# A change to a kernel

A Trainium2 kernel in raw Bass. Each change is traced through the code before it is run; then its result is given, and at the end why.

## The inputs

From the reference program:

~~~python
D_MODEL = 1024
BATCH = 1
SEQ = 256
DEPTH = 1
HEAD_DIM = 64
SWA_HEADS = 8
SWA_KV_HEADS = 2
SWA_WINDOW = 128
SWA_BLOCK = 128
MOBA_HEADS = 8
MOBA_BLOCK = 256
MOBA_TOPK = 3
MOBA_Q_CHUNK = 16
N_EXPERTS = 64
TOP_K = 8
N_GROUPS = 8
TOPK_GROUPS = 4
EXPERT_FF = 256
SHARED_FF = 256
ROUTED_SCALE = 2.5
DISPATCH_BLOCK = 128
DEEPNORM_ALPHA = (2.0 * DEPTH) ** 0.25
DEEPNORM_BETA = (8.0 * DEPTH) ** -0.25
LN_EPS = 1e-5
NEG_INF = -1e30
SWA_Q_W = SWA_HEADS * HEAD_DIM
SWA_KV_W = SWA_KV_HEADS * HEAD_DIM
MOBA_W = MOBA_HEADS * HEAD_DIM
IN_COLS = SWA_Q_W + 2 * SWA_KV_W + 3 * MOBA_W + 2 * D_MODEL
kernel_name = "hybrid_swa_moba_gated_moe_deepnorm"
F32 = jnp.float32
_drawn_inputs = setup_inputs
def setup_inputs(seed: int = 0) -> dict:
    key = jax.random.key(seed)
    ks = jax.random.split(key, 18)
    D, L, E, F = D_MODEL, DEPTH, N_EXPERTS, EXPERT_FF
    nrm = jax.random.normal
    col_scale = np.ones((IN_COLS,), np.float32)
    va0 = SWA_Q_W + SWA_KV_W
    col_scale[va0:va0 + SWA_KV_W] = DEEPNORM_BETA
    vb0 = SWA_Q_W + 2 * SWA_KV_W + 2 * MOBA_W
    col_scale[vb0:vb0 + MOBA_W] = DEEPNORM_BETA
    return {
        "x": nrm(ks[0], (BATCH, SEQ, D), F32),
        "w_in": nrm(ks[1], (L, D, IN_COLS), F32) * (D ** -0.5) * jnp.asarray(col_scale),
        "swa_sinks": nrm(ks[2], (L, SWA_HEADS), F32) * 0.5,
        "w_branch_swa": nrm(ks[3], (L, SWA_Q_W, D), F32) * (SWA_Q_W ** -0.5) * DEEPNORM_BETA,
        "w_branch_moba": nrm(ks[4], (L, MOBA_W, D), F32) * (MOBA_W ** -0.5) * DEEPNORM_BETA,
        "w_out": nrm(ks[5], (L, D, D), F32) * (D ** -0.5) * DEEPNORM_BETA,
        "ln1_g": 1.0 + 0.05 * nrm(ks[6], (L, D), F32),
        "ln1_b": 0.02 * nrm(ks[7], (L, D), F32),
        "w_router": nrm(ks[8], (L, D, E), F32) * (D ** -0.5),
        "router_bias": 0.01 * nrm(ks[9], (L, E), F32),
        "w_exp_gate": nrm(ks[10], (L, E, D, F), F32) * (D ** -0.5) * DEEPNORM_BETA,
        "w_exp_up": nrm(ks[11], (L, E, D, F), F32) * (D ** -0.5) * DEEPNORM_BETA,
        "w_exp_down": nrm(ks[12], (L, E, F, D), F32) * (F ** -0.5) * DEEPNORM_BETA,
        "w_sh_gate": nrm(ks[13], (L, D, SHARED_FF), F32) * (D ** -0.5) * DEEPNORM_BETA,
        "w_sh_up": nrm(ks[14], (L, D, SHARED_FF), F32) * (D ** -0.5) * DEEPNORM_BETA,
        "w_sh_down": nrm(ks[15], (L, SHARED_FF, D), F32) * (SHARED_FF ** -0.5) * DEEPNORM_BETA,
        "ln2_g": 1.0 + 0.05 * nrm(ks[16], (L, D), F32),
        "ln2_b": 0.02 * nrm(ks[17], (L, D), F32),
    }
def setup_inputs(seed=0):
    import zlib
    import numpy as np
    out = dict(_drawn_inputs(seed))
    spreads = {}
    factors = {'swa_sinks': 8.0, 'router_bias': 2.677, 'ln2_b': 2.881}
    for name, (base, spread) in spreads.items():
        noise = np.random.default_rng([zlib.crc32(name.encode()), seed]).standard_normal(out[name].shape)
        drawn = base * np.exp(spread * noise) if base else spread * noise
        out[name] = __import__('jax').numpy.asarray(drawn.astype(out[name].dtype))
    for name, factor in factors.items():
        out[name] = (out[name] * factor).astype(out[name].dtype)
    return out
~~~

## The kernel

This version passes the check below. Parts that the changes do not touch are left out, as marked.

~~~python
from contextlib import ExitStack
import concourse.bass as bass
from concourse import mybir
F32 = mybir.dt.float32
F32R = mybir.dt.float32r
BF16 = mybir.dt.bfloat16
I32 = mybir.dt.int32
ALU = mybir.AluOpType
ACT = mybir.ActivationFunctionType
AX_X = mybir.AxisListType.X
P = 128
SEQ = 256
TILES = SEQ // P
D = 1024
KC = D // P
# ... lines 16 to 18 left out
N_EXPERTS = 64
N_GROUPS = 8
PER_GROUP = N_EXPERTS // N_GROUPS
# ... lines 22 to 27 left out
BIG = 3e38
IN_COLS = 4352
CHUNK = 768
N_CHUNKS = -(-IN_COLS // CHUNK)
K_COL = 512
GATE_COL = 2304
RING = 6
SLOT = 3 * KC * FF
W_UP = KC * FF
W_DOWN = 2 * KC * FF
SLOTS = 64
PAIRS = N_EXPERTS // 2
ROUNDS = SEQ // SLOTS
# ... lines 41 to 47 stand in the diff
ATT_SCALE = HEAD_DIM ** -0.5
QKV_UNITS = 16
GATE_UNITS = 2 * D // P
UNITS = QKV_UNITS + GATE_UNITS
FIRST_OF_CHUNK = (1, 2, 6, 12, 16, 22, 28)
def heads_of(pair):
    if pair < SWA_PAIRS:
# ... lines 55 to 60 stand in the diff
    return "act", QKV_UNITS // 2 + unit - QKV_UNITS + 1
def block_program(nc, x, w_in, swa_sinks, w_branch_swa, w_branch_moba, w_out, ln1_g, ln1_b, w_router, router_bias,
                  w_exp_gate, w_exp_up, w_exp_down, w_sh_gate, w_sh_up, w_sh_down, ln2_g, ln2_b, out):
    with ExitStack() as ctx:
        def sem(name):
            return ctx.enter_context(nc.semaphore(name))
        bank = [ctx.enter_context(nc.psum_tensor(f"bank{i}", [P, 512], F32)) for i in range(8)]
        ring_at, h_at = 0, RING * SLOT
        const_at = h_at + TILES * D
        gates_at = const_at + 896
        work_at = gates_at + GATE_UNITS * SEQ
        sbuf_base = -(-nc.sbuf_base // 32) * 32
        sbuf_end = nc.sbuf_usable_end
        def at(name, offset, shape, dt=F32):
            n = mybir.dt.size(dt)
            for s in shape:
                n *= s
            assert sbuf_base + 4 * offset + n <= sbuf_end, name
            return nc.alloc_sbuf_tensor_at(name, [P, *shape], dt, offset=sbuf_base + 4 * offset)
        ring = at("ring", ring_at, [RING, SLOT])
        h_sb = at("h_sb", h_at, [TILES, D])
        ident = at("ident", const_at, [P])
        before = at("before", const_at + 128, [P], BF16)
        ones = at("ones", const_at + 192, [P], BF16)
        place_ids = at("place_ids", const_at + 256, [SLOTS])
        wr_sb = at("wr_sb", const_at + 320, [KC, N_EXPERTS])
        bias_r = at("bias_r", const_at + 832, [N_EXPERTS])[:, :]
        gates = at("gates", gates_at, [GATE_UNITS, SEQ])
        tables = at("tables", gates_at, [GATE_UNITS * SEQ])
        att = at("att", work_at, [HEAD_PAIRS, SEQ])
        q_swa, q_moba = att[:, 0:SWA_PAIRS, :], att[:, SWA_PAIRS:HEAD_PAIRS, :]
        k_swa = at("k_swa", work_at + 2048, [SEQ])[:, :]
        v_swa = at("v_swa", work_at + 2304, [TILES, P])[:, :, :]
        k_moba = at("k_moba", work_at + 2560, [4, SEQ])
        v_moba = at("v_moba", work_at + 3584, [TILES, 512])
        prob = at("prob", work_at + 4608, [2, 2, 384])
        hT = at("hT", work_at + 6144, [KC, SEQ])
        dist_swa = at("dist_swa", work_at + 8192, [384])
        dist_moba = at("dist_moba", work_at + 8576, [384])
        xT = at("xT", work_at + 2560, [KC, SEQ])
        xT_lo = at("xT_lo", work_at + 6144, [KC, SEQ], F32R)
        xT_hi = at("xT_hi", gates_at, [KC, SEQ], F32R)
        xT_hi_kept = at("xT_hi_kept", ring_at + SLOT + 4 * D, [KC, SEQ], F32R)
        chunk_lo = [at(f"chunk_lo{c}", ring_at + c * SLOT, [SLOT], F32R) for c in range(N_CHUNKS)]
        w_hi = [at(f"w_hi{i}", gates_at + KC * SEQ + i * D, [KC, P], F32R) for i in range(2)]
        w_hi += [at("w_hi2", ring_at + (RING - 1) * SLOT + W_DOWN, [KC, P], F32R)]
        w_hi_gate = [at(f"w_hi_gate{i}", ring_at + 2 * (i // 2) * SLOT + (4 + i % 2) * D, [KC, P], F32R) for i in range(4)]
        w_hi_v = [at("w_hi_v0", ring_at + 4 * D, [KC, SEQ], F32R), at("w_hi_v1", gates_at + KC * SEQ, [KC, SEQ], F32R)]
        q_lo = [at("q_lo0", work_at + 1024, [KC, P], F32R), at("q_lo1", work_at + 4608, [KC, P], F32R)]
        SLOT_3 = ring_at + 3 * SLOT
        att_lo = at("att_lo", work_at, [HEAD_PAIRS, SEQ], F32R)
        att_hi = at("att_hi", SLOT_3 + 2 * D, [HEAD_PAIRS, SEQ], F32R)
        mix_lo = at("mix_lo", gates_at, [KC, SEQ], F32R)
        mix_hi = at("mix_hi", gates_at + KC * SEQ, [KC, SEQ], F32R)
        branch_hi_at = [SLOT_3 + 4 * D, SLOT_3 + 5 * D, ring_at + 4 * D, ring_at + 5 * D, ring_at + SLOT + 4 * D, ring_at + SLOT + 5 * D]
        branch_hi = [at(f"branch_hi{i}", a, [KC, P], F32R) for i, a in enumerate(branch_hi_at)]
        out_hi_at = [work_at + 6144, work_at + 7168, work_at + 4608, SLOT_3 + 4 * D, SLOT_3 + 5 * D]
        out_hi = [at(f"out_hi{i}", a, [D], F32R) for i, a in enumerate(out_hi_at)]
        ln1_gb = at("ln1_gb", work_at + 2560, [2, D])
        sh_silu = at("sh_silu", work_at + 3072, [2, SEQ])
        sh_hidT = at("sh_hidT", work_at + 3584, [2, SEQ])
        h_part = [at(f"h_part{i}", work_at + 1024 * i, [TILES, D], BF16) for i in range(3)]
        y_top = at("y_top", work_at + 3072, [D], F32R)
        y_rest = at("y_rest", work_at + 4096, [D], F32R)
        choiceT = [at(f"choiceT{i}", work_at + 5120 + 256 * i, [SEQ], F32R) for i in range(3)]
        choose = [at(f"choose{i}", work_at + 5888 + 128 * i, [TILES, P], BF16) for i in range(3)]
        choose_w = [at(f"choose_w{i}", work_at + 6272 + 256 * i, [TILES, P]) for i in range(3)]
        xg = at("xg", work_at + 7040, [KC, P])
        silu_sb = at("silu_sb", work_at + 8064, [FF])
        hid = at("hid", work_at + 8320, [FF])
        hidT = at("hidT", work_at + 8576, [FF])
        choice_wT = at("choice_wT", work_at + 8832, [SEQ])
        def piece(base, at, shape):
            n = 1
            for s in shape:
                n *= s
            v = base[:, at:at + n]
            if len(shape) == 2:
                v = v.rearrange("p (a b) -> p a b", b=shape[1])
            if len(shape) == 3:
                v = v.rearrange("p (a b c) -> p a b c", b=shape[1], c=shape[2])
            return v
# ... lines 143 to 151 left out
        W66 = N_EXPERTS + EXTRA
        r_exp = piece(tables, 0, (TILES, N_EXPERTS))
        r_one = piece(tables, 128, (TILES, N_EXPERTS))
        score = piece(tables, 256, (TILES, N_EXPERTS))
        biased = piece(tables, 384, (TILES, N_EXPERTS))
# ... lines 157 to 163 left out
        masked = piece(tables, 768, (TILES, N_EXPERTS))
        expert_top = piece(tables, 896, (TILES, 8))
        expert_marked = piece(tables, 912, (TILES, N_EXPERTS))
# ... lines 167 to 171 left out
        masked_sum = piece(tables, 1088, (TILES, N_EXPERTS))
        chosen = piece(tables, 1280, (TILES * N_EXPERTS // 2,)).bitcast(BF16).rearrange("p (t e) -> p t e", t=TILES)
# ... lines 174 to 176 left out
        h_rem = piece(tables, 1792, (TILES, D))
        ln_tables = at("ln_tables", work_at + 8192, [64])
        ln_stats = piece(ln_tables, 0, (TILES, 12))
        ln_mv = piece(ln_tables, 24, (TILES, 2))
        ln_rstd = piece(ln_tables, 28, (TILES, 1))
# ... lines 182 to 185 left out
        ln2_gb = piece(ring[:, RING - 2, :], 0, (2, D))
# ... lines 187 to 196 left out
        pool_step, const_ready = sem("pool_step"), sem("const_ready")
# ... lines 198 to 204 left out
        gate_sum, gate_ready = sem("gate_sum"), sem("gate_ready")
# ... lines 206 to 210 left out
        branch_done, w_out_done = sem("branch_done"), sem("w_out_done")
        ln_var_ready, ln_root_ready, ln_rstd_ready, ln_norm = sem("ln_var_ready"), sem("ln_root_ready"), sem("ln_rstd_ready"), sem("ln_norm")
        ln_dve, ln_pool = sem("ln_dve"), sem("ln_pool")
        h_turned, hT_act, hT_dve = sem("h_turned"), sem("hT_act"), sem("hT_dve")
        logits_done, logit_exp = sem("logits_done"), sem("logit_exp")
        chosen_ready, lines_done, over_ready = sem("chosen_ready"), sem("lines_done"), sem("over_ready")
        shared_gu, shared_silu, shared_hid, shared_done = sem("shared_gu"), sem("shared_silu"), sem("shared_hid"), sem("shared_done")
        choose_ready, choose_w_ready = sem("choose_ready"), sem("choose_w_ready")
# ... lines 219 to 224 left out
        R_LO, R_HI, R_GU, R_T = bank[0], bank[1], bank[2], bank[3]
        acc = [bank[4], bank[5], bank[6], bank[7]]
        w_out_bank = [bank[0], bank[1], bank[6], bank[7]]
        def static_zero(*counts):
            return all(isinstance(c, int) for c in counts) and sum(counts) == 0
# ... lines 230 to 242 left out
        def unit_outputs():
            res = []
            for u in range(QKV_UNITS):
                b = bank[u % 2]
# ... lines 247 to 256 left out
                else:
                    half = slice(256 * (u - 14), 256 * (u - 13))
                    res.append((v_moba[:, :, half], b[:, :].rearrange("p (t n) -> p t n", t=TILES)))
            return res
        def unit_weights(u):
            if 2 <= u < 6:
                w, _ = chunk_view(0)
                w = w[:, :, 0:K_COL].rearrange("p k (g h d) -> p k g h d", g=2, h=SWA_PAIRS)[:, :, :, u - 2, :]
# ... lines 265 to 300 left out
        def branch_weights(b, j):
            cols = slice(j * P, (j + 1) * P)
            return (ring[:, b, 0:4 * D].rearrange("p (c n) -> p c n", c=4)[:, :, cols],
                    chunk_lo[b][:, 0:4 * D].rearrange("p (c n) -> p c n", c=4)[:, :, cols])
        def out_weights(k):
            slot, row = (2, k) if k < 6 else (3, k - 6)
            return ring[:, slot, row * D:(row + 1) * D], chunk_lo[slot][:, row * D:(row + 1) * D]
# ... lines 308 to 310 left out
        def _(sp):
# ... lines 312 to 326 left out
            sp.dma_start(h_sb[:, 0, :], x[0, 0:P, :]).then_inc(x_in[0], 16)
            w_in_v = w_in[0].rearrange("(k p) n -> p k n", p=P)
            for c in range(N_CHUNKS):
                v, w = chunk_view(c)
                if c == 0:
                    for cols, loaded in ((slice(K_COL, w), kv_swa_in), (slice(0, K_COL), w_in_in[0])):
                        sp.dma_start(v[:, :, cols], w_in_v[:, :, cols]).then_inc(loaded, 16)
# ... lines 334 to 336 left out
            b0 = ring[:, 0, 0:4 * D].rearrange("p (c n) -> p c n", c=4)
# ... lines 338 to 340 left out
            sp.dma_start(ring[:, 1, 0:4 * D].rearrange("p (c n) -> p c n", c=4),
# ... lines 342 to 344 left out
            sp.dma_start(ring[:, 2, 0:4 * D].rearrange("p (k n) -> p k n", k=4), w_out_v[:, 0:4]).then_inc(w_out_in[0], 16)
            sp.wait_ge(proj_done, QKV_UNITS + 6)
            sp.dma_start(ring[:, 3, 0:2 * D].rearrange("p (k n) -> p k n", k=2), w_out_v[:, 6:8]).then_inc(w_out_in[1], 16)
# ... lines 348 to 351 left out
            sp.wait_ge(att_ready, HEAD_PAIRS)
            sp.wait_ge(proj_done, UNITS)
            sp.dma_start(ring[:, 2, 4 * D:6 * D].rearrange("p (k n) -> p k n", k=2), w_out_v[:, 4:6]).then_inc(w_out_in[2], 16)
# ... lines 355 to 360 left out
            sp.wait_ge(w_out_done, 2)
# ... lines 362 to 386 left out
            for t in range(TILES):
                sp.wait_ge(ln_dve, TILES + t + 1)
                sp.wait_ge(ln_pool, TILES + t + 1)
                sp.dma_start(out[0, t * P:(t + 1) * P, :], h_sb[:, t, :]).then_inc(out_done, 16)
            sp.wait_ge(out_done, 16 * TILES)
        @block.gpsimd
        def _(pool):
            n = 0
            def step(ins):
                nonlocal n
                n += 1
                ins.then_inc(pool_step, 1)
                pool.wait_ge(pool_step, n)
            step(pool.memset(ident[:, :], 0.0))
            pool.affine_select(out=ident[:, :], in_=ident[:, :], compare_op=ALU.not_equal, fill=1.0,
                               base=0, pattern=[[-1, P]], channel_multiplier=1).then_inc(const_ready, 1)
# ... lines 403 to 411 left out
            step(pool.memset(ones[:, :], 1.0))
            step(pool.affine_select(out=before[:, :], in_=ones[:, :], compare_op=ALU.is_gt, fill=0.0,
                                    base=0, pattern=[[1, P]], channel_multiplier=-1))
            pool.iota(place_ids[:, :], [[1, SLOTS]], base=1, channel_multiplier=0,
                      allow_small_or_imprecise_dtypes=True).then_inc(const_ready, 1)
# ... lines 417 to 428 left out
            for pr in range(HEAD_PAIRS):
                if pr < HEAD_PAIRS - 2:
                    split_lo(pool, QKV_UNITS + 2 * pr + 4)
                pool.wait_ge(proj_act, QKV_UNITS // 2 + 2 * pr + 2)
                g = gates[:, 2 * pr:2 * pr + 2, :]
                pool.tensor_scalar(g, g, 1.0, None, ALU.add).then_inc(gate_sum, 1)
                if pr < HEAD_PAIRS - 2:
                    split_lo(pool, QKV_UNITS + 2 * pr + 5)
                else:
                    split_branch_lo(pr - (HEAD_PAIRS - 2))
                if pr == HEAD_PAIRS - 2:
                    pool.wait_ge(att_hi_ready, 1)
                    a = slice(0, SWA_PAIRS)
                    pool.tensor_tensor(att_lo[:, a, :], att[:, a, :], att_hi[:, a, :].bitcast(F32), ALU.subtract).then_inc(att_lo_pool, 1)
            for j in range(2, KC):
                split_branch_lo(j)
            for k in range(KC):
                pool.wait_ge(out_hi_ready, k + 1)
                w, lo = out_weights(k)
                pool.tensor_tensor(lo, w, out_hi[OUT_PLACE[k]][:, :].bitcast(F32), ALU.subtract).then_inc(out_lo_ready, 1)
# ... lines 449 to 458 stand in the diff
                    pool.wait_ge(rem_ready, 1)
                    pool.wait_ge(part_ready, 2)
                    pool.tensor_tensor(h_part[2][:, :, :], h_rem, h_part[1][:, :, :], ALU.subtract).then_inc(part_ready, 1)
        @block.scalar
        def _(act):
            act.dma_start(h_sb[:, 1, :], x[0, P:2 * P, :]).then_inc(x_in[1], 16)
            act.dma_start(sinks, swa_sinks[0:1, :].partition_broadcast(P)).then_inc(sinks_in, 16)
            act.dma_start(bias_r, router_bias[0:1, :].partition_broadcast(P)).then_inc(bias_in, 16)
            act.dma_start(wr_sb[:, :, :], w_router[0].rearrange("(k p) e -> p k e", p=P)).then_inc(router_in, 16)
            for t in range(TILES):
                act.wait_ge(x_turned, 2 * t + 1)
                act.activation(xT[:, 0:4, t * P:(t + 1) * P], bank[4 + 2 * t][:, :].rearrange("p (k n) -> p k n", k=4),
                               ACT.Copy).then_inc(xT_act, 1)
            for t in range(TILES):
                for g in range(2):
                    if g == 1:
                        act.wait_ge(xT_dve, t + 1)
                    act.activation(xT_hi[:, 4 * g:4 * g + 4, t * P:(t + 1) * P],
                                   bank[4 + 2 * t + g][:, :].rearrange("p (k n) -> p k n", k=4), ACT.Copy).then_inc(xT_hi_ready, 1)
# ... lines 478 to 487 left out
            def exponentials(pr):
                for h in range(2):
                    i = 2 * pr + h
                    act.wait_ge(max_done, i + 1)
                    for part, cols in enumerate((slice(0, 256), slice(256, 384))):
                        p_ap = prob[:, pr % 2, h, cols]
                        last = act.activation(p_ap, p_ap, ACT.Exp, bias=neg_max[:, i, part:part + 1], scale=ATT_SCALE,
                                              accum_out=row_sum[:, i, part:part + 1])
                    if pr < SWA_PAIRS:
# ... lines 497 to 499 left out
            def gate_exp(g):
                act.wait_ge(proj_done, QKV_UNITS + g + 1)
                act.activation(gates[:, g, :], bank[g % 2][:, 0:SEQ], ACT.Exp, scale=-1.0).then_inc(proj_act, 1)
            def take_att(pr):
                att = q_swa[:, pr, :] if pr < SWA_PAIRS else q_moba[:, pr - SWA_PAIRS, :]
                act.wait_ge(pv_done, pr + 1)
                act.activation(att, bank[4][:, 0:SEQ], ACT.Copy).then_inc(att_ready, 1)
            def split_att_hi(first, end):
                act.wait_ge(att_ready, end)
                act.wait_ge(proj_done, QKV_UNITS + 6)
                act.activation(att_hi[:, first:end, :], att[:, first:end, :], ACT.Copy).then_inc(att_hi_ready, 1)
# ... lines 511 to 522 left out
            def split_out_hi(k):
                if k == 0:
                    act.wait_ge(w_out_in[0], 16)
                elif k == 2:
                    act.wait_ge(prob_turned, 2 * HEAD_PAIRS)
# ... lines 528 to 537 left out
            for pr in range(HEAD_PAIRS):
                gate_exp(2 * pr)
                if pr >= 1:
                    take_att(pr - 1)
                if pr < HEAD_PAIRS - 2:
                    split_hi(act, QKV_UNITS + 2 * pr + 4)
                if pr < HEAD_PAIRS - 1:
                    exponentials(pr + 1)
                gate_exp(2 * pr + 1)
                for h in range(2):
                    act.wait_ge(prob_turned, 2 * pr + h + 1)
                    if pr >= 2:
                        act.wait_ge(pv_done, pr - 1)
                    act.activation(probT[:, pr % 2, h, :], bank[5 + h][:, 0:384], ACT.Copy).then_inc(probT_ready, 1)
                if pr < HEAD_PAIRS - 2:
                    split_hi(act, QKV_UNITS + 2 * pr + 5)
# ... lines 554 to 561 stand in the diff
                split_branch_hi(j)
            for j in range(KC):
                if j in (1, 2):
                    split_branch_hi(5 + j)
                if j in (3, 4, 5):
                    split_out_hi(j - 3)
                act.wait_ge(mixed, j + 1)
                act.activation(mix_hi[:, j, :], gates[:, j, :], ACT.Copy).then_inc(mix_hi_ready, 1)
            for k in range(3, KC):
                split_out_hi(k)
            def load_table(function):
                act.activation(unused, ident[:, 0:1], function)
            def root(l, t):
                act.wait_ge(ln_var_ready, l * TILES + t + 1)
                act.activation(ln_root[:, t, :], ln_var[:, t, :], ACT.Sqrt).then_inc(ln_root_ready, 1)
            def take_turned_h(t, g):
                act.wait_ge(h_turned, 2 * t + g + 1)
                act.activation(hT[:, 4 * g:4 * g + 4, t * P:(t + 1) * P],
# ... lines 580 to 586 stand in the diff
            root(0, 0)
            centre(0, 0)
            take_turned_h(0, 0)
            take_turned_h(0, 1)
            root(0, 1)
            centre(0, 1)
            load_table(ACT.Exp)
            take_turned_h(1, 0)
            act.wait_ge(ln_dve, TILES)
            act.wait_ge(ln_pool, TILES)
            act.activation(h_part[0][:, :, :], h_sb[:, :, :], ACT.Copy).then_inc(part_ready, 1)
            act.wait_ge(logits_done, 1)
            act.activation(r_exp, bank[0][:, 0:2 * P].rearrange("p (t e) -> p t e", t=TILES)[:, :, 0:N_EXPERTS],
# ... lines 600 to 602 left out
            for c in range(2):
                act.wait_ge(shared_gu, c + 1)
                act.activation(sh_silu[:, c, :], bank[4 + 2 * c][:, 0:SEQ], ACT.Silu).then_inc(shared_silu, 1)
# ... lines 606 to 608 left out
            def take_turned(p, j, rnd, what):
# ... lines 610 to 612 left out
                if "choice" in what:
                    if not static_zero(p + 1, rnd):
# ... lines 615 to 617 left out
            def pair(p, j, rnd, last):
                act.wait_ge(gate_up_done, rnd * PAIRS + p + 1)
                if not static_zero(p, rnd):
                    act.wait_ge(hid_ready, rnd * PAIRS + p)
                act.activation(silu_sb[:, :], R_GU[:, 0:FF], ACT.Silu).then_inc(silu_done, 1)
                if static_zero(p, rnd):
# ... lines 624 to 649 left out
        def _(dve):
            n = 0
            def step(ins):
                nonlocal n
                n += 1
                ins.then_inc(dve_step, 1)
                dve.wait_ge(dve_step, n)
            for t in range(TILES):
                dve.wait_ge(x_turned, 2 * t + 2)
                dve.tensor_copy(xT[:, 4:8, t * P:(t + 1) * P],
                                bank[5 + 2 * t][:, :].rearrange("p (k n) -> p k n", k=4)).then_inc(xT_dve, 1)
            units = unit_outputs()
            for t in range(TILES):
                for g in range(2):
# ... lines 664 to 666 left out
                    v = (slice(None), slice(4 * g, 4 * g + 4), slice(t * P, (t + 1) * P))
# ... lines 668 to 679 left out
            step(dve.tensor_scalar(sinks8, sinks, 1.0 / ATT_SCALE, None, ALU.mult))
            dve.wait_ge(const_ready, 2)
            parts = (slice(0, 256), slice(256, 384))
            def bias(pr):
                dist = dist_swa if pr < SWA_PAIRS else dist_moba
                for h, (slope, head) in enumerate(heads_of(pr)):
# ... lines 686 to 690 left out
                    dve.scalar_tensor_tensor(out=p_ap, in0=dist[:, :], scalar=SLOPES[slope] / ATT_SCALE,
                                             in1=bank[2 + h][:, 0:384], op0=ALU.mult, op1=ALU.add).then_inc(biased_done, 1)
                    dve.wait_ge(biased_done, i + 1)
                    for part, cols in enumerate(parts):
                        last = dve.tensor_reduce(row_max[:, i, part:part + 1], p_ap[:, cols], AX_X, ALU.max)
                    step(last)
                    if pr < SWA_PAIRS:
                        dve.tensor_scalar(neg_max[:, i, :], row_max[:, i, :], sinks8[:, head:head + 1], -ATT_SCALE,
                                          ALU.max, ALU.mult).then_inc(max_done, 1)
                    else:
                        dve.tensor_scalar(neg_max[:, i, :], row_max[:, i, :], -ATT_SCALE, None, ALU.mult).then_inc(max_done, 1)
            def divide(pr):
                for h in range(2):
                    i = 2 * pr + h
                    dve.wait_ge(exp_done, i + 1)
                    if pr < SWA_PAIRS:
                        step(dve.tensor_tensor(row_sum[:, i, :], row_sum[:, i, :], sink_exp[:, i, :], ALU.add))
                    step(dve.reciprocal(inv_sum[:, i, :], row_sum[:, i, :]))
                    for part, cols in enumerate(parts):
                        p_ap = prob[:, pr % 2, h, cols]
                        last = dve.tensor_scalar(p_ap, p_ap, inv_sum[:, i, part:part + 1], None, ALU.mult)
                    last.then_inc(prob_ready, 1)
            def sigmoid(pr):
                dve.wait_ge(gate_sum, pr + 1)
                g = gates[:, 2 * pr:2 * pr + 2, :]
                dve.reciprocal(g, g).then_inc(gate_ready, 1)
            bias(0)
            for pr in range(HEAD_PAIRS):
                divide(pr)
                if pr < HEAD_PAIRS - 1:
                    bias(pr + 1)
                if pr >= 1:
                    sigmoid(pr - 1)
# ... lines 724 to 735 stand in the diff
                    last = dve.tensor_tensor(g, g, bank[2 + 2 * (j % 2) + b][:, 0:SEQ], ALU.mult)
                step(last)
# ... lines 738 to 743 stand in the diff
                    dve.wait_ge(banks_done, t + 1)
                    for half in range(2):
                        cols = slice(512 * half, 512 * half + 512)
                        last = dve.scalar_tensor_tensor(out=h_sb[:, t, cols], in0=h_sb[:, t, cols], scalar=ALPHA,
                                                        in1=banks[2 * t + half][:, :], op0=ALU.mult, op1=ALU.add)
                    step(last)
                    for half in range(2):
                        last = dve.bn_stats(ln_stats[:, t, 6 * half:6 * half + 6], h_sb[:, t, 512 * half:512 * half + 512])
                    step(last)
                    step(dve.bn_aggr(ln_mv[:, t, :], ln_stats[:, t, :]))
# ... lines 754 to 767 stand in the diff
            dve.memset(group_pick, -BIG)
            dve.memset(weight, 0.0)
            step(dve.memset(place, 0.0))
            dve.wait_ge(h_turned, 2 * TILES)
            dve.tensor_copy(hT[:, 4:8, P:SEQ], bank[5][:, :].rearrange("p (k n) -> p k n", k=4)).then_inc(hT_dve, 1)
            dve.wait_ge(logit_exp, 1)
            step(dve.tensor_scalar(r_one, r_exp, 1.0, None, ALU.add))
            step(dve.reciprocal(score, r_one))
            dve.wait_ge(bias_in, 16)
            step(dve.tensor_tensor(biased, score, bias_r.unsqueeze(1).to_broadcast([P, TILES, N_EXPERTS]), ALU.add))
            groups = biased.rearrange("p t (g e) -> p (t g) e", e=PER_GROUP)
            for g in range(TILES * N_GROUPS):
# ... lines 780 to 782 left out
            step(dve.tensor_tensor(group_sum[:, :, 0:N_GROUPS], top2[:, :, :, 0], top2[:, :, :, 1], ALU.add))
# ... lines 784 to 793 left out
            step(dve.tensor_scalar(group_off, group_on, -NEG_INF, NEG_INF, ALU.mult, ALU.add))
# ... lines 795 to 797 left out
            step(dve.tensor_tensor(masked_g, groups, group_on.to_broadcast(spread), ALU.mult))
            step(dve.tensor_tensor(masked_sum_g, masked_g, group_off.to_broadcast(spread), ALU.add))
            for t in range(TILES):
                last = dve.max(expert_top[:, t, :], masked_sum[:, t, :])
            step(last)
            for t in range(TILES):
                last = dve.match_replace(out=expert_marked[:, t, :], in_to_replace=expert_top[:, t, :],
                                         in_values=masked_sum[:, t, :], imm_value=BIG)
            step(last)
            dve.tensor_scalar(chosen, expert_marked, BIG, None, ALU.is_equal).then_inc(chosen_ready, 1)
            dve.wait_ge(chosen_ready, 1)
            step(dve.tensor_tensor(masked, score, chosen, ALU.mult))
            step(dve.tensor_reduce(weight_sum, masked, AX_X, ALU.add))
            step(dve.reciprocal(weight_inv, weight_sum))
            for t in range(TILES):
# ... lines 813 to 821 stand in the diff
                                     op0=ALU.add, op1=ALU.mult)
            step(dve.tensor_reduce(most, lines[:, TILES, :], AX_X, ALU.max))
            step(dve.tensor_scalar(over_f, most, SLOTS + 0.5, None, ALU.is_gt))
            dve.tensor_copy(over, over_f).then_inc(over_ready, 1)
            dve.wait_ge(const_ready, 2)
            def choose_for(q, j):
                shape = [P, TILES, 2, SLOTS]
                dve.tensor_tensor(choose[j][:, :, :].rearrange("p t (e s) -> p t e s", e=2),
                                  place[:, :, bass.ds(2 * q, 2)].unsqueeze(3).to_broadcast(shape),
                                  place_ids[:, :].unsqueeze(1).unsqueeze(1).to_broadcast(shape), ALU.is_equal).then_inc(choose_ready, 1)
            def weigh(q, j, rnd):
                shape = [P, TILES, 2, SLOTS]
                dve.wait_ge(choose_ready, rnd * (PAIRS + 1) + q + 1)
                dve.tensor_tensor(choose_w[j][:, :, :].rearrange("p t (e s) -> p t e s", e=2),
                                  weight[:, :, bass.ds(2 * q, 2)].unsqueeze(3).to_broadcast(shape),
                                  choose[j][:, :, :].rearrange("p t (e s) -> p t e s", e=2), ALU.mult).then_inc(choose_w_ready, 1)
# ... lines 838 to 840 left out
            def form_choiceT(q, j, rnd):
                dve.wait_ge(turned_ready, rnd * (PAIRS + 1) + q + 1)
                dve.tensor_scalar(choiceT[j][:, :], choice_wT[:, :], 0.0, None, ALU.is_gt).then_inc(choice_ready, 1)
            def pair(p, j, rnd, last):
                if not last:
                    if not static_zero(p, rnd):
                        dve.wait_ge(turned, rnd * (PAIRS + 1) + p)
                    choose_for(p + 2, (j + 2) % UNROLL)
                dve.wait_ge(silu_done, rnd * PAIRS + p + 1)
                dve.scalar_tensor_tensor(out=hid[:, :], in0=silu_sb[:, :], scalar=place_weight[j], in1=R_GU[:, FF:2 * FF],
                                         op0=ALU.mult, op1=ALU.mult).then_inc(hid_ready, 1)
                if not last:
                    weigh(p + 2, (j + 2) % UNROLL, rnd)
                    take_hi(p + 1, rnd)
                    form_choiceT(p + 1, (j + 1) % UNROLL, rnd)
                for half, b in enumerate((R_LO, R_HI)):
                    cols = slice(512 * half, 512 * half + 512)
                    dve.wait_ge(y_top_ready, 2 * (rnd * PAIRS + p) + half + 1)
                    dve.tensor_tensor(y_rest[:, cols], b[:, :], y_top[:, cols].bitcast(F32), ALU.subtract).then_inc(y_ready, 1)
            def all_pairs(rnd):
# ... lines 861 to 866 stand in the diff
                with dve.Fori(0, (PAIRS - 2) // UNROLL) as it:
                    for i in range(UNROLL):
                        pair(it * UNROLL + (1 + i), (1 + i) % UNROLL, rnd, False)
                pair(PAIRS - 1, (PAIRS - 1) % UNROLL, rnd, True)
            all_pairs(0)
            dve.wait_ge(over_ready, 1)
            more = dve.value_load(over[0:1, 0:1], min_val=0, max_val=1)
            with dve.If(more == 1):
                with dve.Fori(1, ROUNDS) as rnd:
                    dve.wait_ge(turned, rnd * (PAIRS + 1))
                    dve.tensor_scalar(place_ids[:, :], place_ids[:, :], float(SLOTS), None, ALU.add).then_inc(round_ready, 1)
                    dve.wait_ge(round_ready, rnd)
                    all_pairs(rnd)
            layer_norm(1, ln2_gb, ln2_in, acc, moe_done)
        @block.tensor
        def _(pe):
            def turn(banks, done):
                for t in range(TILES):
                    for g in range(2):
                        for kk in range(4):
                            k = 4 * g + kk
                            last = pe.transpose(banks[2 * t + g][:, kk * P:(kk + 1) * P], h_sb[:, t, k * P:(k + 1) * P], ident[:, :])
                        last.then_inc(done, 1)
            pe.wait_ge(const_ready, 1)
            for t in range(TILES):
                pe.wait_ge(x_in[t], 16)
            turn([bank[4], bank[5], bank[6], bank[7]], x_turned)
            pe.wait_ge(xT_act, 2)
            pe.wait_ge(xT_dve, 2)
            def project(u):
                b = bank[u % 2]
# ... lines 898 to 907 left out
                else:
# ... lines 909 to 920 left out
                    if u in (14, 15):
                        for t in range(TILES):
                            toks = slice(t * P, (t + 1) * P)
# ... lines 924 to 935 left out
            def score(pr):
                q = q_swa[:, pr, :] if pr < SWA_PAIRS else q_moba[:, pr - SWA_PAIRS, :]
                k = k_swa if pr < SWA_PAIRS else k_moba[:, pr - SWA_PAIRS, :]
                for h in range(2):
                    rows = slice(64 * h, 64 * h + 64)
                    if pr >= 1:
                        pe.wait_ge(biased_done, 2 * (pr - 1) + h + 1)
                    pe.matmul(bank[2 + h][:, 0:256], q[rows, P:SEQ], k[rows, 0:SEQ], start=True, stop=True)
                    pe.matmul(bank[2 + h][:, 256:384], q[rows, 0:P], k[rows, 0:P], start=True, stop=True).then_inc(scores_done, 1)
            def turn_prob(pr):
                for h in range(2):
# ... lines 947 to 949 left out
                    for to, fr in ((0, 256), (128, 0), (256, 128)):
                        last = pe.transpose(bank[5 + h][:, to:to + P], prob[:, pr % 2, h, fr:fr + P], ident[:, :])
                    last.then_inc(prob_turned, 1)
            def times_v(pr):
# ... lines 954 to 956 left out
                for h, (_, head) in enumerate(heads_of(pr)):
                    rows = slice(64 * h, 64 * h + 64)
                    if pr < SWA_PAIRS:
# ... lines 960 to 962 left out
                    pe.matmul(bank[4][rows, 0:SEQ], v[0], probT[:, pr % 2, h, 0:256], start=True, stop=False)
                    last = pe.matmul(bank[4][rows, P:SEQ], v[1], probT[:, pr % 2, h, 256:384], start=False, stop=True)
# ... lines 965 to 968 left out
            for pr in range(HEAD_PAIRS):
# ... lines 970 to 972 left out
                if pr < HEAD_PAIRS - 1:
# ... lines 974 to 976 left out
            times_v(HEAD_PAIRS - 1)
            pe.wait_ge(att_lo_pool, 1)
            pe.wait_ge(biased_done, 2 * HEAD_PAIRS)
            for j in range(KC):
# ... lines 981 to 983 left out
                for b in range(2):
                    lo = branch_weights(b, j)[1]
                    hi = branch_hi[BRANCH_PLACE[j]]
                    for c in range(4):
                        i = 4 * b + c
                        if j == 0 and i >= SWA_PAIRS:
                            pe.wait_ge(att_lo_dve, 1 if i < HEAD_PAIRS - 1 else 2)
                        for n, (w, a) in enumerate(((hi[:, i, :], att_hi), (lo[:, c, :], att_hi), (hi[:, i, :], att_lo))):
                            last = pe.matmul(bank[2 + 2 * (j % 2) + b][:, 0:SEQ], w, a[:, i, :],
                                             start=(c == 0 and n == 0), stop=(c == 3 and n == 2))
                last.then_inc(branch_done, 1)
            def project_out(k, t):
                pe.wait_ge(mix_ready, k + 1)
                pe.wait_ge(out_lo_ready, k + 1)
                hi, lo = out_hi[OUT_PLACE[k]], out_weights(k)[1]
                toks = slice(t * P, (t + 1) * P)
                for half in range(2):
                    cols = slice(512 * half, 512 * half + 512)
                    for n, (a, w) in enumerate(((mix_hi, hi), (mix_lo, hi), (mix_hi, lo))):
                        last = pe.matmul(w_out_bank[2 * t + half][:, :], a[:, k, toks], w[:, cols],
# ... lines 1004 to 1016 stand in the diff
                    for kk in range(4):
                        k = 4 * g + kk
                        last = pe.transpose(bank[2 + 2 * t + g][:, kk * P:(kk + 1) * P], h_sb[:, t, k * P:(k + 1) * P], ident[:, :])
                    last.then_inc(h_turned, 1)
                pe.wait_ge(hT_act, 2 + t)
                if t == 0:
                    pe.wait_ge(router_in, 16)
                else:
                    pe.wait_ge(hT_dve, 1)
                for k in range(KC):
                    last = pe.matmul(bank[0][:, t * P:(t + 1) * P], hT[:, k, t * P:(t + 1) * P],
# ... lines 1028 to 1048 stand in the diff
                    for half in range(2):
                        for c in range(2):
                            last = pe.matmul(acc[2 * t + half][:, :], sh_hidT[:, c, t * P:(t + 1) * P],
                                             slot_down(4)[:, c, 512 * half:512 * half + 512],
                                             start=(c == 0), stop=(c == 1))
                last.then_inc(shared_done, 1)
            def gather(q, j, rnd):
                pe.wait_ge(choose_ready, rnd * (PAIRS + 1) + q + 1)
                for g, (b, done) in enumerate(((R_LO, gather_lo), (R_HI, gather_hi))):
                    for kk in range(4):
                        k = 4 * g + kk
                        for t in range(TILES):
                            for i, part in enumerate(h_part):
# ... lines 1062 to 1064 left out
            def turn_choice(q, j, rnd):
                pe.wait_ge(choose_w_ready, rnd * (PAIRS + 1) + q + 1)
                for t in range(TILES):
                    last = pe.transpose(R_T[:, 256 + t * P:256 + (t + 1) * P], choose_w[j][:, t, :], ident[:, :])
                return last
            def scatter(j, done=None):
                for t in range(TILES):
                    for half in range(2):
                        for y in (y_top, y_rest):
                            last = pe.matmul(acc[2 * t + half][:, :], choiceT[j][:, t * P:(t + 1) * P],
# ... lines 1075 to 1077 left out
            def pair(p, turn_no, j, rnd, first, last_pair):
# ... lines 1079 to 1086 left out
                if static_zero(p, rnd):
# ... lines 1088 to 1142 left out
def kernel(**inputs):
# ... lines 1144 to 1152 left out
    out = nc.dram_tensor("out_0_dram", (1, SEQ, D), F32, kind="ExternalOutput").ap()
# ... lines 1154 to 1156 left out
~~~

## The check

Each version is built for the chip and then run in the instruction-level simulator with its race detector on. The run must end, and the outputs must be finite and agree with the reference within bounds. A version can fail by a data race, a semaphore race, a deadlock, NaN or inf, wrong values, a read of memory that it has not written, or a refusal by the build. The simulator fills memory that was never written with NaN and refuses most reads of bytes that still belong to an earlier tile.

## Change 1, to the kernel above

~~~diff
--- before.py
+++ after.py
@@ -41,7 +41,6 @@
 UNROLL = RING // 2
 LOADS_PEELED = UNROLL
 EXTRA = 2
-LN_DVE_COLS, LN_POOL_COLS = slice(0, 768), slice(768, D)
 SWA_PAIRS = SWA_HEADS // 2
 HEAD_PAIRS = (SWA_HEADS + MOBA_HEADS) // 2
 SLOPES = [2.0 ** (-8.0 * (i + 1) / (SWA_HEADS + MOBA_HEADS)) for i in range(SWA_HEADS + MOBA_HEADS)]
@@ -55,6 +54,9 @@
         return [(pair, pair), (pair + SWA_PAIRS, pair + SWA_PAIRS)]
     c = pair - SWA_PAIRS
     return [(SWA_HEADS + 2 * c + i, 2 * c + i) for i in range(2)]
+def ln_columns(layer_norm, tile):
+    edge = 384 if (layer_norm, tile) == (1, 0) else 768
+    return slice(0, edge), slice(edge, D)
 def evacuated(unit):
     if unit < QKV_UNITS:
         return ("act" if unit % 2 == 0 else "dve"), unit // 2 + 1
@@ -449,10 +451,11 @@
             for l, (gb, loaded) in enumerate(((ln1_gb, ln1_in), (ln2_gb, ln2_in))):
                 pool.wait_ge(loaded, 32)
                 for t in range(TILES):
-                    v = h_sb[:, t, LN_POOL_COLS]
+                    cols = ln_columns(l, t)[1]
+                    v = h_sb[:, t, cols]
                     pool.wait_ge(ln_norm, l * TILES + t + 1)
-                    step(pool.tensor_tensor(v, v, gb[:, 0, LN_POOL_COLS], ALU.mult))
-                    pool.tensor_tensor(v, v, gb[:, 1, LN_POOL_COLS], ALU.add).then_inc(ln_pool, 1)
+                    step(pool.tensor_tensor(v, v, gb[:, 0, cols], ALU.mult))
+                    pool.tensor_tensor(v, v, gb[:, 1, cols], ALU.add).then_inc(ln_pool, 1)
                 if l == 0:
                     pool.wait_ge(part_ready, 1)
                     pool.tensor_tensor(h_rem, h_sb[:, :, :], h_part[0][:, :, :], ALU.subtract).then_inc(rem_ready, 1)
@@ -554,8 +557,8 @@
                 if pr == HEAD_PAIRS - 2:
                     split_branch_hi(0)
                     split_att_hi(0, SWA_PAIRS)
+            split_att_hi(SWA_PAIRS, HEAD_PAIRS - 1)
             split_branch_hi(1)
-            split_att_hi(SWA_PAIRS, HEAD_PAIRS - 1)
             take_att(HEAD_PAIRS - 1)
             split_att_hi(HEAD_PAIRS - 1, HEAD_PAIRS)
             for j in range(2, 6):
@@ -580,7 +583,7 @@
                                bank[2 + 2 * t + g][:, :].rearrange("p (k n) -> p k n", k=4), ACT.Copy).then_inc(hT_act, 1)
             def centre(l, t):
                 act.wait_ge(ln_rstd_ready, l * TILES + t + 1)
-                v = h_sb[:, t, LN_POOL_COLS]
+                v = h_sb[:, t, ln_columns(l, t)[1]]
                 act.activation(v, v, ACT.Identity, bias=ln_shift[:, t, :], scale=ln_rstd[:, t, :]).then_inc(ln_norm, 1)
             act.wait_ge(const_ready, 1)
             load_table(ACT.Sqrt)
@@ -724,12 +727,13 @@
             for group, a in enumerate((slice(SWA_PAIRS, HEAD_PAIRS - 1), slice(HEAD_PAIRS - 1, HEAD_PAIRS))):
                 dve.wait_ge(att_hi_ready, group + 2)
                 dve.tensor_tensor(att_lo[:, a, :], att[:, a, :], att_hi[:, a, :].bitcast(F32), ALU.subtract).then_inc(att_lo_dve, 1)
-            sigmoid(HEAD_PAIRS - 1)
             def mix_rest(j):
                 dve.wait_ge(mix_hi_ready, j + 1)
                 dve.tensor_tensor(mix_lo[:, j, :], gates[:, j, :], mix_hi[:, j, :].bitcast(F32), ALU.subtract).then_inc(mix_ready, 1)
-            dve.wait_ge(gate_ready, HEAD_PAIRS)
+            dve.wait_ge(gate_ready, HEAD_PAIRS - 1)
             for j in range(KC):
+                if j == KC - 2:
+                    dve.wait_ge(gate_ready, HEAD_PAIRS + 1)
                 dve.wait_ge(branch_done, j + 1)
                 for b in range(2):
                     g = gates[:, KC * b + j, :]
@@ -738,6 +742,11 @@
                 dve.tensor_tensor(gates[:, j, :], gates[:, j, :], gates[:, KC + j, :], ALU.add).then_inc(mixed, 1)
                 if j >= 1:
                     mix_rest(j - 1)
+                if j in (2, 4):
+                    if j == 2:
+                        dve.wait_ge(gate_sum, HEAD_PAIRS)
+                    g = gates[:, GATE_UNITS - 2 + (j == 4), :]
+                    dve.reciprocal(g, g).then_inc(gate_ready, 1)
             mix_rest(KC - 1)
             def layer_norm(l, gb, loaded, banks, banks_done):
                 for t in range(TILES):
@@ -754,14 +763,15 @@
                     dve.tensor_scalar(ln_var[:, t, :], ln_mv[:, t, 1:2], LN_EPS, None, ALU.add).then_inc(ln_var_ready, 1)
                     if t == 0:
                         dve.wait_ge(loaded, 32)
-                    v = h_sb[:, t, LN_DVE_COLS]
-                    step(dve.scalar_tensor_tensor(out=v, in0=v, scalar=ln_mv[:, t, 0:1], in1=gb[:, 0, LN_DVE_COLS],
+                    cols = ln_columns(l, t)[0]
+                    v = h_sb[:, t, cols]
+                    step(dve.scalar_tensor_tensor(out=v, in0=v, scalar=ln_mv[:, t, 0:1], in1=gb[:, 0, cols],
                                                   op0=ALU.subtract, op1=ALU.mult))
                     dve.wait_ge(ln_root_ready, l * TILES + t + 1)
                     step(dve.reciprocal(ln_rstd[:, t, :], ln_root[:, t, :]))
                     dve.scalar_tensor_tensor(out=ln_shift[:, t, :], in0=ln_mv[:, t, 0:1], scalar=-1.0, in1=ln_rstd[:, t, :],
                                              op0=ALU.mult, op1=ALU.mult).then_inc(ln_rstd_ready, 1)
-                    dve.scalar_tensor_tensor(out=v, in0=v, scalar=ln_rstd[:, t, :], in1=gb[:, 1, LN_DVE_COLS],
+                    dve.scalar_tensor_tensor(out=v, in0=v, scalar=ln_rstd[:, t, :], in1=gb[:, 1, cols],
                                              op0=ALU.mult, op1=ALU.add).then_inc(ln_dve, 1)
             layer_norm(0, ln1_gb, ln1_in, w_out_bank, w_out_done)
             dve.memset(group_sum, -BIG)
@@ -813,9 +823,10 @@
                 last = dve.tensor_scalar(weight[:, t, 0:N_EXPERTS], masked[:, t, :], weight_inv[:, t, :], ROUTED_SCALE,
                                          ALU.mult, ALU.mult)
             step(last)
-            for c in range(2):
+            def shared_hidden(c):
                 dve.wait_ge(shared_silu, c + 1)
                 dve.tensor_tensor(sh_hidT[:, c, :], sh_silu[:, c, :], bank[5 + 2 * c][:, 0:SEQ], ALU.mult).then_inc(shared_hid, 1)
+            shared_hidden(0)
             dve.wait_ge(lines_done, 1)
             lines = bank[3][:, 0:3 * N_EXPERTS].rearrange("p (t e) -> p t e", t=3)
             dve.scalar_tensor_tensor(out=place[:, :, 0:N_EXPERTS], in0=lines[:, 0:TILES, :], scalar=1.0, in1=chosen,
@@ -861,6 +872,8 @@
                 for q in range(2):
                     choose_for(q, q)
                     weigh(q, q, rnd)
+                if static_zero(rnd):
+                    shared_hidden(1)
                 take_hi(0, rnd)
                 form_choiceT(0, 0, rnd)
                 pair(0, 0, rnd, False)
@@ -1004,13 +1017,14 @@
                                          start=(k == 0 and n == 0), stop=(k == KC - 1 and n == 2))
                 return last
             pe.wait_ge(proj_act, QKV_UNITS // 2 + GATE_UNITS)
-            for k in range(KC - 2):
+            for k in range(KC // 2):
                 for t in range(TILES):
                     last = project_out(k, t)
                 last.then_inc(out_step, 1)
             for t in range(TILES):
-                project_out(KC - 2, t)
-                project_out(KC - 1, t).then_inc(w_out_done, 1)
+                for k in range(KC // 2, KC):
+                    last = project_out(k, t)
+                last.then_inc(w_out_done, 1)
             for t in range(TILES):
                 for g in range(2):
                     pe.wait_ge((ln_dve, ln_pool)[g], t + 1)
@@ -1028,21 +1042,24 @@
                                      wr_sb[:, k, :].unsqueeze(1).to_broadcast([P, 2, N_EXPERTS]),
                                      start=(k == 0), stop=(k == KC - 1))
             last.then_inc(logits_done, 1)
+            def find_places():
+                pe.wait_ge(const_ready, 2)
+                pe.wait_ge(chosen_ready, 1)
+                cols = [slice(i * N_EXPERTS, (i + 1) * N_EXPERTS) for i in range(3)]
+                pe.matmul(bank[3][:, cols[0]], before[:, :], chosen[:, 0, :], start=True, stop=True)
+                pe.matmul(bank[3][:, cols[1]], ones[:, :], chosen[:, 0, :], start=True, stop=False)
+                pe.matmul(bank[3][:, cols[1]], before[:, :], chosen[:, 1, :], start=False, stop=True)
+                pe.matmul(bank[3][:, cols[2]], ones[:, :], chosen[:, 0, :], start=True, stop=False)
+                pe.matmul(bank[3][:, cols[2]], ones[:, :], chosen[:, 1, :], start=False, stop=True).then_inc(lines_done, 1)
             pe.wait_ge(shared_in, 48)
             for c in range(2):
                 for i, w in enumerate((slot_gate(4), slot_up(4))):
+                    if (c, i) == (1, 1):
+                        find_places()
                     for k in range(KC):
                         last = pe.matmul(bank[4 + 2 * c + i][:, 0:SEQ], w[:, k, c * P:(c + 1) * P], hT[:, k, :],
                                          start=(k == 0), stop=(k == KC - 1))
                 last.then_inc(shared_gu, 1)
-            pe.wait_ge(const_ready, 2)
-            pe.wait_ge(chosen_ready, 1)
-            cols = [slice(i * N_EXPERTS, (i + 1) * N_EXPERTS) for i in range(3)]
-            pe.matmul(bank[3][:, cols[0]], before[:, :], chosen[:, 0, :], start=True, stop=True)
-            pe.matmul(bank[3][:, cols[1]], ones[:, :], chosen[:, 0, :], start=True, stop=False)
-            pe.matmul(bank[3][:, cols[1]], before[:, :], chosen[:, 1, :], start=False, stop=True)
-            pe.matmul(bank[3][:, cols[2]], ones[:, :], chosen[:, 0, :], start=True, stop=False)
-            pe.matmul(bank[3][:, cols[2]], ones[:, :], chosen[:, 1, :], start=False, stop=True).then_inc(lines_done, 1)
             def shared_down():
                 pe.wait_ge(shared_hid, 2)
                 for t in range(TILES):
~~~

### Trace

1. Hunks in order.
 - Constants: `LN_DVE_COLS`/`LN_POOL_COLS` go; `ln_columns(l, t)` gives edge 384 for (1, 0), else 768.
 - Pool layer norm and ACT `centre`: column slices of `h_sb` and `gb`.
 - ACT: `split_att_hi(SWA_PAIRS, HEAD_PAIRS - 1)` now precedes `split_branch_hi(1)`.
 - DVE mixing: `sigmoid(7)` goes; the reciprocals of gates 14 and 15 move into trips j = 2 and 4; the `gate_ready` waits become 7 and 9.
 - DVE `layer_norm`: column slices.
 - DVE: `shared_hidden(1)` moves out of the routing code into `all_pairs(0)`, after two `choose_for`/`weigh`.
 - PE: output projection splits at k = 4 instead of 6.
 - PE: `find_places` (bank 3, `lines_done`) moves in front of the shared matmuls with (c, i) = (1, 1).

2. Layer norm columns. Do the three engines agree? Pool takes `ln_columns(l, t)[1]`, ACT the same, DVE `[0]`. At (1, 0) DVE covers 0:384 and the others 384:1024; elsewhere the edge is 768. The slices are disjoint and cover 1024. ACT's write waits for `ln_rstd_ready`, which DVE raises after `bn_stats`; Pool waits for `ln_norm`. The store waits for both `ln_dve` and `ln_pool` at `TILES + t + 1`. In DVE, `cols` is reassigned after the half loops are done. Layer 0 still uses 768, so PE's transposes meet the same column owners as before.

3. ACT reorder. `split_att_hi(4, 7)` waits `att_ready` 7. Trip pr = 7 runs `take_att(6)`, giving 7, before this point, and `proj_done` 22 comes from PE projections that do not need this step. The `att_hi_ready` counts stay 1, 2, 3. Waits inside `split_branch_hi` are left out; nothing printed makes the new order circular.

4. Gates. Trip j uses gates j and 8 + j. At entry `gate_ready` is 7, so gates 0 to 13 are reciprocals; trips 0 to 5 use 8 to 13 at most. At j = 2 DVE waits `gate_sum` 8 and inverts gate 14 (`GATE_UNITS - 2 + 0`), count 8; at j = 4 gate 15, count 9. Trip 6 waits `HEAD_PAIRS + 1` = 9 and uses 14; trip 7 uses 15. Does `mix_hi`, which lies over gates 8 to 15, clobber gate 14 early? ACT writes `mix_hi[:, 6]` only after `mixed` 7, raised in trip 6. No clash.

5. Could the `gate_sum` wait at j = 2 be circular? Pool raises `gate_sum` 8 in its trip 7, which needs `proj_act` and earlier branch splits, none of them waiting for DVE's trip 2. Satisfiable.

6. Output projection. k = 0 to 3 run for both t, then t = 0 with k = 4 to 7, then t = 1. Banks 0, 1 serve t = 0 and 6, 7 serve t = 1; `start` falls at k = 0 and `stop` at k = 7. `out_step` now peaks at 4 instead of 6. Its waiters are left out; with five `out_hi` places, k = 5, 6, 7 reuse freed places, and whether a wait exceeds 4 cannot be read here.

7. `find_places` placement. At (1, 1) it waits `chosen_ready` 1, which DVE raises from the logits without needing `shared_gu`. Bank 3 was copied out before `hT_act` 2, waited for by PE. Bank 6's group is closed and bank 7's not yet open. DVE's `shared_hidden(0)` needs `shared_gu` 1, raised after c = 0, before this. No deadlock. The fact that matters later: `lines_done` now rises before the eight matmuls of (1, 1), which read `hT[:, k, :]` for k = 0 to 7.

8. What did the removed `shared_hidden(1)` wait carry? `dve.wait_ge(shared_silu, 2)` follows ACT's Silu, which follows `shared_gu` 2, which PE raises on its last matmul reading `hT`. Formerly this stood before every DVE write made in routing after it. Now, before `all_pairs`, DVE has only `shared_silu` 1 (c = 0) and `lines_done` 1, plus `const_ready`.

9. Which bytes does DVE write between `lines_done` and the moved wait? `place` and `over` are small tables; `choose[0]` and `choose[1]` sit at work_at + 5888 to 6144; `choose_w[0]` at 6272 to 6528; `choose_w[1]` at 6528 to 6784. `hT` is `work_at + 6144`, 8 × 256 = 2048 words, to 8192. So `choose[0]`, `choose[1]` end exactly at its start, but `choose_w[0]` covers `hT` k = 0 tokens 128 to 255 and k = 1 tokens 0 to 127; `choose_w[1]` covers k = 1 tokens 128 to 255 and k = 2 tokens 0 to 127.

10. Does anything else order `weigh(0, 0, 0)` after the (1, 1) matmuls? `all_pairs` opens with `for q in range(2): choose_for(q, q); weigh(q, q, rnd)`. `choose_for` waits for nothing; `weigh` waits `choose_ready` q + 1, raised by DVE itself. Lines 838 to 840 stand between definitions and line 861 opens the loop, so no unseen wait is needed here. `shared_hidden(1)` comes after both `weigh` calls, too late.

11. Does PE order help? `lines_done` is attached to the last matmul of `find_places`; the eight matmuls into bank 7 are issued after it, and the Trainium skill, in its TensorE page, has matmuls starting and completing in program order. `lines_done` therefore says nothing about those later reads. The skill's architecture overview states that engines run in parallel and synchronise only through semaphores. PE reads `hT` k = 0, 1, 2 while DVE runs about half a dozen short instructions and writes `choose_w`. The pair is unordered on every schedule.

12. Remaining: bank 7 is read by `shared_hidden(1)` after `shared_silu` 2, and `shared_down` waits `shared_hid` 2, so bank reuse holds. `static_zero(0)` is true only for round 0, so it runs once.

13. Ranking. The `out_step` limit rests on unseen lines and is set aside. The certain fault is DVE's `choose_w[0]`/`[1]` write against PE's `hT` read for the second shared up-projection; wrong values could follow, but the race detector should report the unordered pair first. A data race is forecast.

Verdict before the run: it fails with a data race (chance of passing: 4 in 100).

### Result

The version failed with a data race.

~~~text
RaceCondition: Single-core race (core 0)
WRITE(choose_w0_118) without proper synchronization with prior op READ(hT_65) which is PE instruction #1286, but this WRITE is only synchronized with PE instructions through #1285.
Prior Instruction I-3554 :  PE Matmult out=[dt.float32@bank7_set:[[512, 128], [1, 256]]] in=[dt.float32@hT_65_set:[[2048, 128], [1, 256]], dt.float32@ring_49_set+26752:[[36864, 128], [1, 128]]] start_tensor_calc=True stop_tensor_calc=False tile_size=(128, 128) tile_position=(0, 0) 
Current Instruction I-1648 : DVE TensorTensor wait:S[choose_ready]>=1 out=[dt.float32@choose_w0_118_set:[[256, 128], [1, 256]]] in=[dt.float32@tables_58_set+1408:[[4096, 128], [66, 2], [1, 2], [0, 64]], dt.bfloat16@choose0_115_set:[[256, 128], [1, 256]]] op=AluOpType.mult  update:S[choose_w_ready]++1
~~~

## Trying a fix

Steps 8 to 11 found this. PE #1286 opens bank7 from `hT` k = 0, with ring offset 26752 = 4 × 6144 + 2048 + 128, the up weights at c = 1; #1285 ends `find_places`. DVE needs `shared_gu` 2 before its first `weigh`; waiting there keeps `shared_hidden(1)` deferred.

~~~diff
--- before.py
+++ after.py
@@ -872,4 +872,6 @@
                 for q in range(2):
                     choose_for(q, q)
+                    if static_zero(q, rnd):
+                        dve.wait_ge(shared_gu, 2)
                     weigh(q, q, rnd)
                 if static_zero(rnd):
~~~

`shared_gu` reaches 2 on PE's last matmul that reads `hT`, so both round-0 `choose_w` writes follow every such read. PE needs no `choose_w` to get there, only `chosen_ready`, which DVE raised earlier, so no cycle appears. `choose[0]` and `choose[1]` end at `hT`'s start and may stay early. The remaining risk is a later fault, such as a lost order around bank 7 or the final layer norm; the printed waits seem to cover both. Chance of passing: 88 in 100.

The patched version passed the check.

The run confirms that the wait closes the reported pair and that no later fault stops the check; the patched version was not run on a chip. It cures the fault. It gives up the overlap of the first `weigh` with the `(1, 1)` matmuls, and keeps `shared_hidden(1)` deferred. Of the two early choices, only `choose[0]` stays early: `choose_for(1, 1)` follows the first `weigh` in DVE's program and so stands behind the new wait too. The forecast's "only `chosen_ready`" is too narrow: PE also waits for `const_ready` 2 and `shared_in` 48. The code that loads the shared weights is left out, so that this adds no cycle rests on the passing run and not on printed lines.

## Why change 1 failed

A semaphore increment orders only what the raising engine had finished or knew from its own waits to be finished, so `lines_done` cannot cover reads issued after it. Before the change both `shared_silu` waits stood before `all_pairs`, and `lines_done` rose after the last shared matmul that reads `hT`. A chip is exposed too: the Trainium skill's architecture overview says engines synchronize only through semaphores, so the write may corrupt the shared up-projection (not run).

The trace in hindsight. The forecast was right, and steps 8 to 11 decided it. The `choose_w[1]` pair, which the message does not name, follows from the same ranges and is closed by the same wait.

Step 3 rested on unseen waits in `split_branch_hi`, step 5 on those in `split_branch_lo`, and step 6 left the `out_step` waiters open. The patched version keeps all three edits, so these doubts close for the simulator; the chip is not settled.

To carry over. When a change moves a wait later on one engine, or a semaphore increment earlier on another, list what the waiting engine now reads and writes without the order that it had before. Compare those address ranges with what the other engine may still read or write at that point. Where two ranges meet and at least one side writes, some remaining wait must order the pair.
